# A change to a kernel

A Trainium2 kernel in raw Bass. Each change is traced through the code before it is run; then its result is given, and at the end why.

## The inputs

From the reference program:

~~~python
D_MODEL = 1024
BATCH = 1
SEQ = 1024
DEPTH = 1
CHUNK = 64
N_MEM = 256
EPS = 1e-6
GLA_HEADS = 4
GLA_DK = 64
GLA_DV = 128
GLA_WIDTH = GLA_HEADS * GLA_DV
GLA_KW = GLA_HEADS * GLA_DK
GATE_RANK = 16
GATE_TAU = 16.0
SG_WIDTH = D_MODEL - GLA_WIDTH
SG_GROUPS = 4
SG_GROUP_CH = SG_WIDTH // SG_GROUPS
SG_BLOCK = 128
X_HEADS = 4
X_HEAD_DIM = D_MODEL // X_HEADS
D_FF = -(-8 * D_MODEL // (3 * 256)) * 256
OFF_Q = 0
OFF_K = OFF_Q + GLA_KW
OFF_V = OFF_K + GLA_KW
OFF_G = OFF_V + GLA_WIDTH
OFF_A = OFF_G + GLA_WIDTH
OFF_U = OFF_A + GATE_RANK
OFF_SV = OFF_U + SG_WIDTH
D_IN = OFF_SV + SG_WIDTH
kernel_name = "hybrid_gla_gmlp_memxattn_sandwich"
_drawn_inputs = setup_inputs
def setup_inputs(seed: int = 0) -> dict:
    key = jax.random.key(seed)
    ks = jax.random.split(key, 24)
    L = DEPTH
    def w(k, shape, fan_in):
        return jax.random.normal(k, shape, jnp.float32) * (fan_in ** -0.5)
    def gain(k, shape):
        return 1.0 + 0.02 * jax.random.normal(k, shape, jnp.float32)
    def small(k, shape):
        return 0.02 * jax.random.normal(k, shape, jnp.float32)
    return {
        "x": jax.random.normal(ks[0], (BATCH, SEQ, D_MODEL), jnp.float32),
        "mem": jax.random.normal(ks[1], (BATCH, N_MEM, D_MODEL), jnp.float32),
        "norm_mix_pre": gain(ks[2], (L, D_MODEL)),
        "w_in": w(ks[3], (L, D_MODEL, D_IN), D_MODEL),
        "w_gate_up": w(ks[4], (L, GATE_RANK, GLA_KW), GATE_RANK),
        "b_gate": 0.5 + 0.1 * jax.random.normal(ks[5], (L, GLA_KW), jnp.float32),
        "gla_onorm": gain(ks[6], (L, GLA_WIDTH)),
        "sg_ln_g": gain(ks[7], (L, SG_WIDTH)),
        "sg_ln_b": small(ks[8], (L, SG_WIDTH)),
        "w_spatial": 0.5 * w(ks[9], (L, SG_GROUPS, SG_BLOCK, SG_BLOCK), SG_BLOCK),
        "b_spatial": gain(ks[10], (L, SG_GROUPS, SG_BLOCK)),
        "w_out": w(ks[11], (L, GLA_WIDTH + SG_WIDTH, D_MODEL), GLA_WIDTH + SG_WIDTH),
        "norm_mix_post": gain(ks[12], (L, D_MODEL)),
        "norm_x_pre": gain(ks[13], (L, D_MODEL)),
        "norm_mem": gain(ks[14], (L, D_MODEL)),
        "w_xq": w(ks[15], (L, D_MODEL, D_MODEL), D_MODEL),
        "w_xkv": w(ks[16], (L, D_MODEL, 2 * D_MODEL), D_MODEL),
        "w_xo": w(ks[17], (L, D_MODEL, D_MODEL), D_MODEL),
        "norm_x_post": gain(ks[18], (L, D_MODEL)),
        "norm_ffn_pre": gain(ks[19], (L, D_MODEL)),
        "w_ffn_gu": w(ks[20], (L, D_MODEL, 2 * D_FF), D_MODEL),
        "w_ffn_down": w(ks[21], (L, D_FF, D_MODEL), D_FF),
        "norm_ffn_post": gain(ks[22], (L, D_MODEL)),
    }
def setup_inputs(seed=0):
    import zlib
    import numpy as np
    out = dict(_drawn_inputs(seed))
    spreads = {}
    factors = {'gla_onorm': 5.458,
     'sg_ln_g': 8.0,
     'sg_ln_b': 8.0,
     'b_spatial': 5.197,
     'norm_mix_post': 3.613,
     'norm_x_pre': 4.205,
     'norm_mem': 2.992,
     'norm_x_post': 13.821,
     'norm_ffn_pre': 11.247,
     'norm_ffn_post': 22.961}
    for name, (base, spread) in spreads.items():
        noise = np.random.default_rng([zlib.crc32(name.encode()), seed]).standard_normal(out[name].shape)
        drawn = base * np.exp(spread * noise) if base else spread * noise
        out[name] = __import__('jax').numpy.asarray(drawn.astype(out[name].dtype))
    for name, factor in factors.items():
        out[name] = (out[name] * factor).astype(out[name].dtype)
    return out
~~~

## The kernel

This version passes the check below. Parts that the changes do not touch are left out, as marked.

~~~python
from contextlib import ExitStack
import concourse.bass as bass
from concourse import mybir
F32 = mybir.dt.float32
F32R = mybir.dt.float32r
ACT = mybir.ActivationFunctionType
ALU = mybir.AluOpType
AX = mybir.AxisListType
P = 128
EPS = 1e-6
CHUNK = 64
HEADS = 4
# ... lines 13 to 18 left out
def build(nc, x, x_t, mem, mem_t, w_in, w_a, w_gate_up, b_gate, sg_ln_g, sg_ln_b,
# ... lines 20 to 23 left out
    KT, TT, MT = D // P, T // P, NM // P
# ... lines 25 to 33 left out
    w_gu, w_down = w_ffn_gu, w_ffn_down[0]
    s_dram = nc.dram_tensor("score_weights", [8, P, 2 * CW], F32, kind="Internal").ap()
    o_dram = nc.dram_tensor("output_weights", [8, P, 2 * CW], F32, kind="Internal").ap()
    x_dram = nc.dram_tensor("residual", [TT, P, D], F32, kind="Internal").ap()
    h_dram = {name: nc.dram_tensor("hidden_" + name, [FP, P, CW], F32, kind="Internal").ap()
              for name in ("a11", "a12", "a21", "a22", "s1", "s2", "s3", "s4")}
    wd_dram = nc.dram_tensor("down_sums", [FP, P, 4, CW], F32, kind="Internal").ap()
    t_dram = [{name: nc.dram_tensor(f"block_{st}_{name}", [2, P, 2 * CW], F32, kind="Internal").ap()
               for name in ("t1", "t2", "t3", "t4")} for st in ("vg", "su")]
    CHUNKS = [("xk", 0), ("xk", 1), ("xq", 0), ("xq", 1), ("xv", 0), ("xv", 1), ("xo", 0), ("xo", 1),
              ("qk", 0), ("wo", 0), ("wo", 1),
              ("s", 0), ("s", 1), ("o", 0), ("o", 1)]
    CNO = {c: n for n, c in enumerate(CHUNKS)}
    SRC = {"xk": (w_xkv, 0), "xv": (w_xkv, 8), "xo": (w_xo, 0), "qk": (w_in, 0), "wo": (w_out, 0), "s": (s_dram, 0), "o": (o_dram, 0)}
    NPIECE = 4 * len(CHUNKS)
    NRAW, NRAW_DEEP, DEEP = 3, 7, 20
    WO0 = 4 * CNO[("wo", 0)]
    def raw_no(p):
        if WO0 <= p < WO0 + 4:
            return NRAW + p - WO0
        return p % NRAW_DEEP if p < DEEP else (p - DEEP) % NRAW
    def raw_uses(p):
        return sum(raw_no(q) == raw_no(p) for q in range(p))
    def raw_before(p):
        return max((q for q in range(p) if raw_no(q) == raw_no(p)), default=None)
    def splits(p):
        return p + 1
    NSPLIT = splits(NPIECE - 1)
    WARM = 13
    SEQ = [("p1", 0), ("p2", 0), ("p1", 1), ("p2", 1)]
    SEQ += [("p5", 0), ("p5", 1), ("p6", 0), ("p6", 1)]
    SEQ += [("p3", 0), ("p7", 0), ("p3", 1), ("p4", 0), ("p7", 1)]
    for i in range(2, FT - 1):
        SEQ += [("p1", i), ("p5", i), ("p2", i), ("p6", i), ("p4", i - 1), ("p3", i), ("p7", i)]
    i = FT - 1
    SEQ += [("p1", i), ("p5", i), ("p2", i), ("p6", i), ("p3", i), ("p7", i), ("p4", i - 1), ("p4", i)]
    PNO = {p: n for n, p in enumerate(SEQ)}
    WD_LAG = 2
    NPROD = len(SEQ)
    T_OF = {"p5": 1, "p7": 2, "p6": 3, "p4": 4}
    DOWN = ["p1", "p2", "p6", "p5", "p7", "p3", "p4"]
    A_OF = {"p1": "a11", "p2": "a12", "p6": "s2", "p5": "s1", "p7": "s3", "p3": "s4", "p4": "a22"}
    B_OF = {"p5": 0, "p7": 1, "p4": 2, "p6": 3}
    PAIRS = len(DOWN) * FP
    def pair_in_ring(m):
        return m < PAIRS - FP
    ORDER = []
    for m in range(PAIRS - FP):
        ORDER.append(m)
        if m >= 8 and m % 5 == 0 and PAIRS - FP + m // 5 - 2 < PAIRS:
            ORDER.append(PAIRS - FP + m // 5 - 2)
    assert sorted(ORDER) == list(range(PAIRS))
    POS = {m: n for n, m in enumerate(ORDER)}
    STEPS = []
    for name, b in CHUNKS:
        if name in ("xk", "xv"):
            STEPS += [(name, b, f) for f in range(4)]
        elif name == "qk":
            STEPS += [("q", 0, f) for f in range(4)]
            STEPS += [("k", 0, t) for t in range(TT)]
            STEPS += [(st, j, i) for st in ("vg", "su") for j in range(7) for i in range(4)]
        elif (name, b) == ("o", 0):
            STEPS += [("o", h, t) for h in range(2) for t in range(4)]
            STEPS += [("o", h, t) for t in range(4, TT) for h in range(2)]
        elif name != "o":
            STEPS += [(name, b, t) for t in range(TT)]
    SNO = {s: n for n, s in enumerate(STEPS)}
    def chunk_of(s):
        if s[0] in ("vg", "su"):
            return None
        return CNO[("qk", 0)] if s[0] in ("q", "k") else CNO[(s[0], s[1])]
    FIRST = {chunk_of(s): n for n, s in reversed(list(enumerate(STEPS)))}
    LAST = {chunk_of(s): n for n, s in enumerate(STEPS)}
    BLOCKS = ["p1", "p2", "p6", "p5", "p3", "p7", "p4"]
    ONTO = ("p6", "p7", "p4")
    NB = 2 * len(BLOCKS)
    VG, SU = SNO["vg", 0, 0], SNO["su", 0, 0]
    def block_end(q):
        return SNO[("vg", "su")[q // NB], q % NB // 2, 3] + 1
    SUF_AT = {VG + t: t for t in range(TT)}
# ... lines 114 to 120 stand in the diff
    MIX_TR = [SU + s for s in (21, 23, 25, 26, 30, 31, 32, 33)]
    S_NO = {"s1": 0, "s2": 1, "s4": 2, "s3": 3}
    S_MAKE_AT = {SNO["k", 0, 0]: "s1", SNO["k", 0, 2]: "s2", VG + 2: "s4"}
    S_SPLIT_AT = {SNO["k", 0, 3]: "s1", VG + 4: "s2", VG + 5: "s4", VG + 13: "s3"}
    BLOCK_AT = {SNO["k", 0, 5]: 0, SNO["k", 0, 6]: 1}
    for q in range(2, 2 * NB):
        BLOCK_AT[block_end(q) - 6 + q % 2] = q
    def freed_by(s):
        if s[0] in ("vg", "su"):
            return None
        return "dve" if s[0] in ("xk", "xq", "xv", "q", "wo", "o") else "act"
    def free_count(n, who):
        return sum(freed_by(s) == who for s in STEPS[:n + 1])
    TR_AT = {n: [] for n in range(len(STEPS) + LAG)}
    for t in range(TT):
        TR_AT[MIX_TR[t]].append(("mix", t))
        TR_AT[SNO["wo", 1, t | 1] + LAG].append(("xn2", t))
        TR_AT[SNO["s", 1, t | 1] + LAG].append(("probs", t))
        TR_AT[SNO["o", 1, t | 1 if t < 4 else t] + LAG].append(("xn3", t))
    XT_AT = dict(zip((12, 15, 25, 26, 27, 28, 30, 32), (0, 1, 6, 7, 2, 3, 4, 5)))
# ... lines 141 to 146 stand in the diff
    SPLIT_AT = {n: [] for n in range(len(STEPS))}
    for c, (name, b) in enumerate(CHUNKS):
        if c == 0:
            continue
        at = {("xq", 1): [("xq", 0, j) for j in (0, 2, 4, 6)],
              ("xv", 0): [("xq", 1, j) for j in (1, 2, 4, 5)]}.get((name, b))
        if (name, b) == ("o", 1):
            at = [("o", 0, j) for j in range(4)]
        if (name, b) == ("wo", 0):
            at = [("su", 4, 3), ("su", 5, 1), ("su", 5, 3), ("su", 6, 1)]
        if at is None:
            f, n = FIRST[c - 1], LAST[c - 1] - FIRST[c - 1] + 1
            at = [STEPS[f + (j * n) // 4] for j in range(4)]
        for j, s in enumerate(at):
            SPLIT_AT[SNO[s]].append(4 * c + j)
    JOBS = [("mem", 0), ("mem", 1)] + [("x", t) for t in range(TT)]
    JOBS += [("gla", t) for t in range(TT - 1)] + [("ln", 0), ("gla", TT - 1)] + [("ln", t) for t in range(1, TT)]
    for st in ("wo", "o"):
        for t in range(TT):
            JOBS += [(st + "_y", t), (st + "_x", t)]
    JOBS += [("ffn_y", t) for t in range(TT)]
    JNO = {j: n for n, j in enumerate(JOBS)}
    def squares(job):
        return sum(j[0] != "ln" for j in JOBS[:JNO[job] + 1])
    def stage_no(m):
        k = (m - 13) % 6
        return k if k < 3 or m < 16 else k + 3
    def stage_uses(no, m):
        return sum(stage_no(q) == no for q in range(m))
    XHS = [(n, t) for n in ("xn2", "xn3") for t in range(TT)]
    XHNO = {g: n for n, g in enumerate(XHS)}
    ctx = ExitStack()
    with ctx:
        base = (nc.sbuf_base + 63) // 64 * 64
        K = 1024
        at = {}
        pos = base
        for name, size in (("columns", 128), ("act_hi", 32 * K), ("act_lo", 32 * K), ("w_hi", 32 * K), ("w_lo", 32 * K),
                           ("raw", 12 * K), ("resid", 32 * K), ("half", 16 * K), ("tok", 8 * K),
                           ("gain", 4 * K), ("spare", 2 * K), ("small", 0)):
            at[name] = pos
            pos += size
        small = [at["small"]]
        def place(name, shape, dt, offset):
            return nc.alloc_sbuf_tensor_at(name, shape, dt, offset=offset)
        def little(name, shape, dt=F32):
            size = 4
            for s in shape[1:]:
                size *= s
            o = small[0]
            small[0] += (size + 31) // 32 * 32
            assert small[0] <= nc.sbuf_usable_end, small[0] - nc.sbuf_usable_end
            return place(name, shape, dt, o)
        act_hi = place("act_hi", [P, KT, T], F32R, at["act_hi"])
        act_lo = place("act_lo", [P, KT, T], F32R, at["act_lo"])
        w_hi = place("w_hi", [P, 2, KT, CW], F32R, at["w_hi"])
        w_lo = place("w_lo", [P, 2, KT, CW], F32R, at["w_lo"])
        raw = place("raw", [P, NRAW, 2, CW], F32, at["raw"])
        raw_act = place("raw_act", [P, KT, T], F32, at["act_hi"])
        memT_raw = place("memT_raw", [P, KT, NM], F32, at["act_hi"])
        xT_raw = place("xT_raw", [P, KT, T], F32, at["act_lo"])
        def raw_buf(p):
            no = raw_no(p)
            if WO0 <= p < WO0 + 4:
                return wo_raw[:, 2 * (p - WO0):2 * (p - WO0) + 2, :]
            return raw[:, no, :, :] if no < NRAW else raw_act[:, no - NRAW + 2, :].rearrange("p (k n) -> p k n", k=2)
        wo_raw = place("wo_raw", [P, KT, CW], F32, at["w_lo"] + 16 * K)
        b_at = [(at["raw"], at["raw"] + 4 * K), (at["raw"] + 8 * K, at["gain"]),
                (at["w_lo"], at["w_lo"] + 4 * K), (at["w_lo"] + 8 * K, at["w_lo"] + 12 * K)]
        b_hi = [place(f"b_hi{i}", [P, 2, CW], F32R, o) for i, (o, _) in enumerate(b_at)]
        b_lo = [place(f"b_lo{i}", [P, 2, CW], F32R, o) for i, (_, o) in enumerate(b_at)]
        b_raw = [place(f"b_raw{i}", [P, 2, CW], F32, o) for i, (_, o) in enumerate(b_at)]
        s_at = {"s1": at["w_lo"] + 16 * K, "s2": at["w_hi"] + 16 * K, "s3": at["w_hi"]}
        s_hi = {n: place(n + "_hi", [P, 4, CW], F32R, o)[:, :, :] for n, o in s_at.items()}
        s_lo = {n: place(n + "_lo", [P, 4, CW], F32R, o + 8 * K)[:, :, :] for n, o in s_at.items()}
        s_raw = {n: place(n + "_raw", [P, 4, CW], F32, o + 8 * K)[:, :, :] for n, o in s_at.items()}
        s_tmp = {n: place(n + "_tmp", [P, 4, CW], F32, s_at[n])[:, :, :] for n in ("s1", "s3")}
        s_hi["s4"], s_lo["s4"], s_raw["s4"] = act_hi[:, 0:4, CW:], act_lo[:, 0:4, CW:], xT_raw[:, 0:4, CW:]
        resid = place("resid", [P, TT, D], F32, at["resid"])
        kv_hi = place("kv_hi", [P, 2 * KT, NM], F32R, at["resid"])
# ... lines 227 to 239 left out
        a_rows = place("a_rows", [P, 2, P], F32, at["spare"])
# ... lines 241 to 249 left out
        VECTORS = [("mem", KT), ("mix", KT), ("x", KT), ("gla", HEADS), ("bsp", HEADS)]
# ... lines 251 to 366 left out
        stored, out_stored = [sem(f"stored{i}") for i in range(9)], sem("out_stored")
        consts = sem("consts")
# ... lines 369 to 375 left out
        squared, rstd_ready, xh_ready = sem("squared"), sem("rstd_ready"), sem("xh_ready")
        tr_done, tr_hi, tr_lo, tr_lower = sem("tr_done"), sem("tr_hi"), sem("tr_lo"), sem("tr_lower")
        mm_done, free_act, free_dve = sem("mm_done"), sem("free_act"), sem("free_dve")
# ... lines 379 to 386 left out
        b_landed, b_hi_done, b_lo_done = [sem(f"b_landed{i}") for i in range(4)], sem("b_hi_done"), sem("b_lo_done")
# ... lines 388 to 402 left out
        u2_stored, p5_stored = stored[0:2], stored[2:5]
        U2_0, P5_0 = ([16 * stage_uses(no, 32) for no in r] for r in (range(2), range(2, 5)))
        r_landed, r_stored, s_stored, pool_sums = sem("r_landed"), sem("r_stored"), sem("s_stored"), sem("pool_sums")
        wd_landed, wd_summed, wd_stored = sem("wd_landed"), sem("wd_summed"), sem("wd_stored")
        pair_landed = b_landed
# ... lines 408 to 424 left out
        def stage_of(m):
            no = stage_no(m)
            if no < 3:
                return stage[:, no, :]
            return stage_a[no - 3][:, :] if no < 6 else stage_b[:, no - 6, :]
# ... lines 430 to 441 left out
        def tr_target(g, b, hi):
            kind, i = g
            w = act_hi if hi else act_lo
            o = i * P + b * CHUNK
            return w[:, :, o:o + CHUNK]
        def tr_bank(g, b):
            return ps[:, TR + 2 * TR_PAIR[TRNO[g]] + b, :].rearrange("p (a n) -> p a n", a=KT)
        def piece_gain(p):
            name, _ = CHUNKS[p // 4]
            if name == "wo":
                return pre["gla"] if p % 4 < 2 else None
# ... lines 453 to 482 left out
        def slot_free(eng, p):
            name, b = CHUNKS[p // 4]
            if name == "wo":
                eng.wait_ge(mm_done, SNO["su", 6 if b else 3, 3] + 1)
            elif p // 4 >= 2:
                eng.wait_ge(mm_done, LAST[p // 4 - 2] + 1)
        block = ctx.enter_context(nc.Block())
        @block.sync
        def _(sp):
            xd = x[0].rearrange("(t p) d -> t p d", p=P)
            def piece(p):
# ... lines 494 to 496 left out
                if name == "wo":
                    sp.wait_ge(mm_done, SNO["su", 5 if b else 3, 3] + 1)
# ... lines 499 to 503 left out
                if name in ("s", "o") and j == 0 and b == 0:
                    for no in range(9):
                        n = stage_uses(no, 16 if name == "s" else 32)
                        if n:
                            sp.wait_ge(stored[no], 16 * n)
# ... lines 509 to 514 left out
            def block_in(q):
                st, j, h = q // NB, q % NB // 2, q % 2
                v = (4, 12)[st]
                if q >= 4:
                    sp.wait_ge(mm_done, block_end(q - 4))
# ... lines 520 to 526 left out
                sp.dma_start(b_raw[q % 4][:, :, :], src.rearrange("p (k n) -> p k n", k=2)).then_inc(b_landed[q % 4], 16)
            def mixer_blocks(first, end):
                for q in range(first, end):
                    if q == 0:
                        sp.wait_ge(mm_done, LAST[CNO[("xo", 1)]] + 1)
# ... lines 532 to 535 left out
                        for no in range(9):
                            sp.wait_ge(stored[no], 16 * stage_uses(no, 32))
                    if q == 2:
                        sp.wait_ge(mm_done, LAST[CNO[("qk", 0)]] + 1)
# ... lines 540 to 554 left out
            for p in range(2, NPIECE):
# ... lines 556 to 558 left out
                if p == 32:
                    sp.wait_ge(mm_done, SNO["xv", 1, 3] + 1)
# ... lines 561 to 565 left out
                if p == WO0 + 3:
                    mixer_blocks(26, 28)
                    sp.wait_ge(mm_done, block_end(25))
# ... lines 569 to 641 left out
            for n, m in enumerate(ORDER):
# ... lines 643 to 645 left out
                if m == 2 * FP:
                    sp.wait_ge(prod, NPROD + FP)
                    sp.wait_ge(h1_done, FT)
                    sp.wait_ge(pool_sums, 3 * FP)
                    for s, n in ((r_stored, 2 * FP), (s_stored, 2 * FP), (wd_stored, 2 * FP)):
                        sp.wait_ge(s, 16 * n)
                    for no, n in enumerate((FP, FP)):
                        sp.wait_ge(u2_stored[no], U2_0[no] + 16 * n)
                    for no, n in enumerate((8, 7, 7)):
                        sp.wait_ge(p5_stored[no], P5_0[no] + 16 * n)
                if 2 * FP < m <= 2 * FP + TT:
                    t = m - 2 * FP - 1
                    sp.dma_start(resid[:, t, :], x_dram[t]).then_inc(x_back[t], 16)
            od = out[0].rearrange("(t p) d -> t p d", p=P)
            for t in range(TT):
                for n, part in enumerate((1, 0) if t >= 4 else (0, 1)):
                    cs = slice(part * CW, (part + 1) * CW)
                    sp.wait_ge(final_ready, 2 * t + 1 + n)
                    sp.dma_start(od[t][:, cs], resid[:, t, cs]).then_inc(out_stored, 16)
            sp.wait_ge(out_stored, 32 * TT)
        @block.gpsimd
        def _(pool):
            own = [0]
            def link(ins):
                own[0] += 1
                ins.then_inc(pool_own, 1)
                pool.wait_ge(pool_own, own[0])
            pool.memset(ident[:, :], 0.0).then_inc(pool_own, 1)
            pool.memset(later[:, :], 1.0).then_inc(pool_own, 1)
            pool.memset(inchunk[:, :], 0.0).then_inc(pool_own, 1)
            pool.memset(mhalf[:, :], -0.5).then_inc(pool_own, 1)
            pool.memset(wg[:, :], 0.0).then_inc(pool_own, 1)
            own[0] = 5
            pool.wait_ge(pool_own, 5)
            pool.affine_select(out=ident[:, :], in_=ident[:, :], compare_op=ALU.not_equal, fill=1.0,
                               base=0, pattern=[[-1, P]], channel_multiplier=1).then_inc(consts, 1)
            link(pool.affine_select(out=later[:, :], in_=later[:, :], compare_op=ALU.is_gt, fill=0.0,
                                    base=0, pattern=[[-1, P]], channel_multiplier=1))
            pool.memset(later[CHUNK:P, 0:CHUNK], 0.0).then_inc(consts, 1)
            pool.memset(inchunk[0:CHUNK, 0:1], 1.0).then_inc(consts, 1)
            pool.memset(inchunk[CHUNK:P, 1:2], 1.0).then_inc(consts, 1)
            pool.wait_ge(consts, 4)
            def rstd_of(job):
                kind, t = job
                if kind == "ln":
                    pool.wait_ge(bn_ready, t + 1)
                    v, n = mv[:, t % 2, 1:2], 1
                    link(pool.tensor_scalar(var[:, 0:1], v, EPS, None, ALU.add))
                else:
                    pool.wait_ge(squared, squares(job))
                    s = squares(job) - 1
                    if kind == "gla":
                        n = 4
                        link(pool.tensor_scalar(var[:, 0:4], ss[:, s % 2, 0:4], x_eps[:, t:t + 1], None, ALU.add))
                    else:
                        n = 1
                        halves = kind in ("wo_y", "o_y") or kind == "ffn_y" and t >= 4
                        if kind == "ffn_y" and t >= 4:
                            pool.wait_ge(c22_squared, t - 3)
                        other = ssh[:, t:t + 1] if halves else ss[:, s % 2, 1:2]
                        link(pool.tensor_scalar(var[:, 0:1], ss[:, s % 2, 0:1], other, EPS,
                                                ALU.add, ALU.add))
                j = JNO[job]
                dst = rstd[:, j % 4, 0:n]
                if kind == "mem":
                    dst = mem_rstd[:, t:t + 1]
                elif kind == "x":
                    dst = x_rstd[:, t:t + 1]
                    link(pool.tensor_scalar(x_eps[:, t:t + 1], var[:, 0:1], EPS, None, ALU.mult))
                ins = pool.tensor_tensor(out=dst, in0=var[:, 0:n], in1=mhalf[:, 0:n], op=ALU.pow)
                ins.then_inc(rstd_ready, 1)
                pool.wait_ge(rstd_ready, j + 1)
            def store(n):
                o, r = divmod(n, 16)
                b, r = divmod(r, 8)
                if o:
                    pool.wait_ge(free_act, free_count(SNO["xo", b, r], "act"))
                else:
                    pool.wait_ge(free_dve, free_count(SNO["xq", b, r], "dve"))
                pool.dma_start((o_dram if o else s_dram)[4 * b + r // 2][:, r % 2 * CW:(r % 2 + 1) * CW],
                               stage_of(n)).then_inc(stored[stage_no(n)], 16)
            rstd_of(("mem", 0))
            rstd_of(("mem", 1))
# ... lines 729 to 741 stand in the diff
                t, v = t_dram[st], (4, 12)[st]
                b11, b21, b12, b22 = (w_in[v + o:v + o + 2] for o in (0, 2, 4, 6))
                dst, src, add = (("t1", b11, False), ("t3", b22, False), ("t1", b12, True), ("t2", t["t1"], False),
                                 ("t2", b22, True), ("t3", b12, True), ("t4", t["t2"], False), ("t4", b21, True))[r]
                if st or r > 1:
                    pool.wait_ge(t_summed, 128 * st + 16 * (r if r > 1 else 0))
                if add:
# ... lines 749 to 772 stand in the diff
                    pool.wait_ge(gla_ready, (t - 3) if t < TT - 1 else 5)
                elif kind == "ln" and t in (0, 1, 2, 4):
                    pool.wait_ge(gla_ready, {0: 4, 1: 6, 2: 7, 4: TT}[t])
# ... lines 776 to 783 stand in the diff
                if i < FP:
                    pool.wait_ge(h0_done, i + 1)
                    pool.dma_start(h_dram["a11"][i], u2).then_inc(u2_stored[i % 2], 16)
                    pool.wait_ge(h1_done, i + 1)
                    pool.dma_start(h_dram["a21"][i], p5).then_inc(p5_stored[i % 3], 16)
                    continue
                k = i - FP
                pool.wait_ge(u2_stored[k % 2], U2_0[k % 2] + 16 * (k // 2 + 1))
                pool.wait_ge(p5_stored[k % 3], P5_0[k % 3] + 16 * (k // 3 + 1))
                if k:
                    pool.wait_ge(r_stored, 32 * k)
                    pool.wait_ge(s_stored, 32 * k)
                pool.dma_start(r11, h_dram["a11"][k]).then_inc(r_landed, 16)
                pool.dma_start(r21, h_dram["a21"][k]).then_inc(r_landed, 16)
                pool.wait_ge(r_landed, 32 * (k + 1))
                link(pool.tensor_tensor(out=r11, in0=r11, in1=r21, op=ALU.subtract))
                pool.dma_start(h_dram["s3"][k], r11).then_inc(r_stored, 16)
                pool.wait_ge(h0_done, i + 1)
                pool.dma_start(h_dram["a12"][k], u2).then_inc(u2_stored[i % 2], 16)
                pool.wait_ge(h1_done, i + 1)
                pool.dma_start(h_dram["a22"][k], p5).then_inc(p5_stored[i % 3], 16)
                pool.tensor_tensor(out=r21, in0=r21, in1=p5, op=ALU.add).then_inc(pool_sums, 1)
                pool.tensor_tensor(out=s2b, in0=p5, in1=r11, op=ALU.subtract).then_inc(pool_sums, 1)
                pool.wait_ge(pool_sums, 3 * k + 2)
                pool.dma_start(h_dram["s1"][k], r21).then_inc(r_stored, 16)
                pool.dma_start(h_dram["s2"][k], s2b).then_inc(s_stored, 16)
                pool.tensor_tensor(out=s4b, in0=u2, in1=s2b, op=ALU.subtract).then_inc(pool_sums, 1)
                pool.wait_ge(pool_sums, 3 * k + 3)
                pool.dma_start(h_dram["s4"][k], s4b).then_inc(s_stored, 16)
            pool.wait_ge(s_stored, 32 * FP)
            pool.wait_ge(r_stored, 32 * FP)
            pool.drain()
            for t in range(TT):
                if t >= 4:
                    pool.wait_ge(final_ready, 2 * (t - 3))
                rstd_of(("ffn_y", t))
        @block.scalar
        def _(act):
            own = [0]
            def link(ins):
                own[0] += 1
                ins.then_inc(act_own, 1)
                act.wait_ge(act_own, own[0])
            memd = mem[0].rearrange("(t p) d -> t p d", p=P)
            xd = x[0].rearrange("(t p) d -> t p d", p=P)
            JUNK = ps[:, Z, :]
            def square(job, parts, junk=JUNK):
                s = squares(job) - 1
                if s >= 2:
                    prev = [j for j in JOBS if j[0] != "ln"][s - 2]
                    act.wait_ge(rstd_ready, JNO[prev] + 1)
                sc = DV ** -0.5 if len(parts) == 4 else D ** -0.5
                for i, p_ in enumerate(parts):
                    w = p_.shape[-1]
                    ins = nc.scalar.activation(junk[:, 0:w], p_, ACT.Square, scale=sc,
                                               accum_out=ss[:, s % 2, i:i + 1])
                    if i < len(parts) - 1:
                        link(ins)
                ins.then_inc(squared, 1)
                act.wait_ge(squared, s + 1)
            def in_square(g):
                kind, t = g
                act.wait_ge(tok_landed[t % 2], 16 * (1 if kind == "mem" else t // 2 + 2))
                square(g, [tok[:, t % 2, 0:CW], tok[:, t % 2, CW:D]])
                if kind == "mem" or t + 2 < TT:
                    u = t if kind == "mem" else t + 2
                    act.dma_start(tok[:, t % 2, :], xd[u]).then_inc(tok_landed[t % 2], 16)
            def tr_evac(g):
                n = TRNO[g]
                if g[0] == "xn3" and g[1] >= 4:
                    act.wait_ge(tr_lower, g[1] - 3)
                else:
                    act.wait_ge(tr_done, n + 1)
                if g[0] == "xn3":
                    t = g[1]
                    b0 = TR + 2 * TR_PAIR[n]
                    both = ps[:, b0:b0 + 2, :].rearrange("p b (a n) -> p (b a) n", a=4)
                    cols = slice(t * P, (t + 1) * P)
                    if t < 4:
                        act.wait_ge(x_back[t], 32)
# ... lines 864 to 889 left out
            def evac(n):
                kind, b, t = STEPS[n]
                if kind in ("xk", "xv"):
                    act.wait_ge(mm_done, n + 1)
                    f = 4 * b + t + (KT if kind == "xv" else 0)
                    nc.scalar.activation(kv_hi[:, f, :], bank(n, NM), ACT.Copy).then_inc(kv_hi_done, 1)
                elif kind == "xo":
                    act.wait_ge(mm_done, n + 1)
                    m = 16 + 8 * b + t
                    if stage_uses(stage_no(m), m):
                        act.wait_ge(stored[stage_no(m)], 16 * stage_uses(stage_no(m), m))
                    if m == 16:
                        act.wait_ge(mm_done, SNO["xv", 1, 3] + 1)
                    nc.scalar.activation(stage_of(m), bank(n), ACT.Copy,
                                         scale=mem_rstd[:, t % MT:t % MT + 1]).then_inc(free_act, 1)
                elif kind == "k":
                    act.wait_ge(mm_done, n + 1)
                    if t == 0:
                        act.wait_ge(consts, 6)
# ... lines 909 to 911 left out
                    nc.scalar.activation(a_rows[:, t % 2, 0:RANK], bank(n, RANK), ACT.Copy,
# ... lines 913 to 919 left out
                elif kind in ("wo", "o"):
                    act.wait_ge(mm_done, n + 1)
# ... lines 922 to 942 left out
            def block_evac(n, st, name, i):
# ... lines 944 to 947 left out
                act.wait_ge(mm_done, n + 1)
                if name == "p1":
                    if st == 0:
                        for no in range(6, 9):
                            act.wait_ge(stored[no], 16 * stage_uses(no, 32))
# ... lines 953 to 991 left out
            def readout(t):
# ... lines 993 to 999 left out
                square(("gla", t), [o_row(t, h) for h in range(HEADS)], spare[:, :])
            def block_split(q):
                act.wait_ge(b_landed[q % 4], 16 * (q // 4 + 1))
                if q >= 4:
                    act.wait_ge(mm_done, block_end(q - 4))
                elif q >= 2:
                    act.wait_ge(mm_done, LAST[CNO[("qk", 0)]] + 1)
# ... lines 1007 to 1026 left out
            def ring_in(n):
# ... lines 1028 to 1030 left out
                else:
                    act.wait_ge(mm_done, LAST[CNO[("o", 0)]] + 1)
# ... lines 1033 to 1056 left out
            def sum34_in(t):
                cols = slice((t - 4) * P, (t - 3) * P)
                act.wait_ge(s4_sum, t - 3)
                act.wait_ge(mm_done, len(STEPS))
# ... lines 1061 to 1095 left out
            def xt_split(k):
# ... lines 1097 to 1101 left out
                else:
                    for no in range(3, 6):
                        act.wait_ge(stored[no], 16 * stage_uses(no, 16))
# ... lines 1105 to 1117 left out
            for n in range(len(STEPS)):
# ... lines 1119 to 1150 left out
                for t in X_SQUARE.get(n, ()):
# ... lines 1152 to 1213 left out
        def _(dve):
# ... lines 1215 to 1310 left out
            def evac(n):
# ... lines 1312 to 1317 left out
                elif kind == "xq":
                    dve.wait_ge(mm_done, n + 1)
                    dve.wait_ge(mem_rows_ready, 2)
                    m = 8 * b + t
                    if stage_uses(stage_no(m), m):
                        dve.wait_ge(stored[stage_no(m)], 16 * stage_uses(stage_no(m), m))
                    nc.vector.tensor_tensor(stage_of(m), bank(n), mem_rows, ALU.mult).then_inc(free_dve, 1)
                elif kind == "q":
                    pair, hf = 1 - t // 2, t % 2
                    dve.wait_ge(mm_done, n + 1)
# ... lines 1328 to 1360 left out
                elif kind == "s":
                    dve.wait_ge(mm_done, n + 1)
# ... lines 1363 to 1382 left out
            def block_add(n, st, name, i):
# ... lines 1384 to 1387 left out
                dve.wait_ge(mm_done, n + 1)
# ... lines 1389 to 1415 left out
            def gated(t):
                dve.wait_ge(rstd_ready, JNO["gla", t] + 1)
                dve.wait_ge(g_ready, t + 1)
                r = rstd[:, JNO["gla", t] % 4, :]
# ... lines 1420 to 1490 left out
            def scan(t):
                dve.wait_ge(u_done, t + 1)
                if t == 0:
                    dve.wait_ge(consts, 7)
# ... lines 1495 to 1605 left out
            for n in range(len(STEPS)):
# ... lines 1607 to 1632 left out
                if n in BN_AT:
                    moments(BN_AT[n])
# ... lines 1635 to 1645 left out
                if n == 5:
                    dve.wait_ge(consts, 1)
# ... lines 1648 to 1656 left out
                if STEPS[n] == ("xo", 1, 7):
                    dve.wait_ge(ws_landed, 16)
                    nc.vector.memset(wsT[CHUNK:P, :, 0:CHUNK], 0.0).then_inc(ws_ready, 1)
                if STEPS[n] == ("q", 0, 0):
                    link(nc.vector.tensor_scalar(mix_neg[:, :], pre["mix"][:, 0:4], -1.0, None, ALU.mult))
                if STEPS[n] == ("q", 0, 2):
                    dve.wait_ge(part_landed, 16)
                    dve.wait_ge(mm_done, SNO["q", 0, 1] + 1)
# ... lines 1665 to 1750 left out
        def _(pe):
# ... lines 1752 to 1756 left out
            def transposes(g):
# ... lines 1758 to 1774 left out
                for j, s in enumerate(tr_source(g)):
# ... lines 1776 to 1780 left out
                    for b in range(2):
                        rows = slice(b * CHUNK, (b + 1) * CHUNK)
                        ins = nc.tensor.transpose(ps[:, bank0 + b, j * CHUNK:(j + 1) * CHUNK], s[rows, :],
                                                  ident[rows, rows])
                ins.then_inc(tr_done, 1)
            def linear(n, t, w=CW, off=0):
# ... lines 1787 to 1796 left out
                ins.then_inc(mm_done, 1)
            def turn_gate(t):
                pe.wait_ge(a_read, t + 1)
                nc.tensor.transpose(a_psum(t), a_rows[:, t % 2, :], ident[:, :]).then_inc(a_turned, 1)
            def gate(t):
                if t == 0:
                    pe.wait_ge(small_landed, 16 * 2)
                    pe.wait_ge(consts, 7)
# ... lines 1805 to 1809 left out
            pe.wait_ge(consts, 1)
            for _ in range(WARM):
                nc.tensor.matmul(ps[:, O, 0:P], ident[:, :], ident[:, :], start=True, stop=True)
            def first_keys(n, t):
# ... lines 1814 to 1835 left out
                ins.then_inc(mm_done, 1)
# ... lines 1837 to 1847 left out
            def update(t):
# ... lines 1849 to 1858 left out
                for pr in range(2):
                    for cc, h in ((0, 2 * pr), (0, 2 * pr + 1), (1, 2 * pr), (1, 2 * pr + 1)):
                        cp = slice(CHUNK * cc, CHUNK * (cc + 1))
# ... lines 1862 to 1866 left out
            def readout(t):
                pe.wait_ge(state_ready, t + 1)
                for pr in range(2):
                    for cc, h in ((0, 2 * pr), (0, 2 * pr + 1), (1, 2 * pr), (1, 2 * pr + 1)):
                        hp = slice(DK * (h % 2), DK * (h % 2) + DK)
                        cs = CW + KW + P * pr + CHUNK * cc
                        ins = nc.tensor.matmul(o_psum(slice(CHUNK * cc, CHUNK * (cc + 1)), h),
                                               resid[hp, t, cs:cs + CHUNK],
# ... lines 1875 to 1887 left out
            def block_product(n, st, j, i):
# ... lines 1889 to 1891 left out
                if name == "p1":
                    if st:
                        pe.wait_ge(xx_act, 8 + i + 1)
                    elif i < MM_BANKS:
                        last = max(m for m in range(n) if m < VG and m % MM_BANKS == i)
# ... lines 1897 to 1911 left out
                need = {"p6": "s2", "p5": "s1", "p3": "s4", "p7": "s3"}.get(name)
# ... lines 1913 to 1927 left out
                ins.then_inc(mm_done, 1)
            for n, (kind, b, t) in enumerate(STEPS):
# ... lines 1930 to 1956 left out
                elif kind in ("xk", "xv"):
# ... lines 1958 to 1963 left out
                    ins.then_inc(mm_done, 1)
                elif kind == "xq":
# ... lines 1966 to 1976 left out
                    ins.then_inc(mm_done, 1)
                elif kind == "xo":
# ... lines 1979 to 1987 left out
                    ins.then_inc(mm_done, 1)
                elif kind == "q":
# ... lines 1990 to 1998 left out
                    ins.then_inc(mm_done, 1)
# ... lines 2000 to 2007 left out
                else:
                    first = {"wo": "mix", "s": "xn2", "o": "probs"}.get(kind)
# ... lines 2010 to 2012 left out
            def product(n):
# ... lines 2014 to 2050 left out
                b = {"p2": z, "p5": y, "p3": y}.get(kind, x)
# ... lines 2052 to 2098 left out
def kernel(**inputs):
# ... lines 2100 to 2105 left out
    inputs = dict(inputs)
# ... lines 2107 to 2134 left out
~~~

## The check

Each version is built for the chip and then run in the instruction-level simulator with its race detector on. The run must end, and the outputs must be finite and agree with the reference within bounds. A version can fail by a data race, a semaphore race, a deadlock, NaN or inf, wrong values, a read of memory that it has not written, or a refusal by the build. The simulator fills memory that was never written with NaN and refuses most reads of bytes that still belong to an earlier tile.

## Change 1, to the kernel above

~~~diff
--- before.py
+++ after.py
@@ -114,7 +114,7 @@
     KV_AT = dict(zip([VG + s for s in (9, 12, 15, 18, 26, 29, 32, 35)], range(TT)))
     O_AT = {n + 2: t for n, t in KV_AT.items()}
     GLA_AT = dict(zip([VG + s for s in (20, 21, 22, 23, 30, 33, 36, 39)], range(TT)))
-    BN_AT = dict(zip([SU + s for s in (8, 10, 12, 14, 25, 26, 27, 28)], range(TT)))
+    BN_AT = dict(zip([SU + s for s in (8, 9, 11, 12, 25, 26, 27, 28)], range(TT)))
     LN_AT = {n + 1: t for n, t in BN_AT.items()}
     SG_AT = dict(zip([SU + s for s in (18, 19, 20, 21, 28, 29, 30, 31)], range(TT)))
     MIX_AT = {n + (t < 4): t for n, t in SG_AT.items()}
@@ -141,6 +141,7 @@
     XT_NO = {k: n for n, k in enumerate(XT_AT.values())}
     XT_BEFORE = dict(zip((10, 12, 14, 16, 18, 20, 22, 24), XT_AT.values()))
     X_SQUARE = {24: (0,), 26: (1,), 48: (2,), 49: (3, 4), 50: (5, 6), 51: (7,)}
+    X_SUMMED = 50
     TRS = [g for n in sorted(TR_AT) for g in TR_AT[n]]
     TRNO = {g: n for n, g in enumerate(TRS)}
     TR_PAIR = [0 if kind == "mix" else (i + 1) % 2 if kind == "xn3" else (n + 1) % 2 for n, (kind, i) in enumerate(TRS)]
@@ -729,13 +730,6 @@
             for r, src in ((0, w_gate_up[0]), (CHUNK, b_gate[0:1, :])):
                 pool.dma_start(wg[r:r + src.shape[0], :], src).then_inc(small_landed, 16)
             at_step = {SNO["xo" if n >= 16 else "xq", n % 16 // 8, n % 8]: n for n in range(32)}
-            for n in range(len(STEPS)):
-                for t in X_SQUARE.get(n, ()):
-                    rstd_of(("x", t))
-                if n in at_step:
-                    store(at_step[n])
-            for no in range(9):
-                pool.wait_ge(stored[no], 16 * stage_uses(no, 32))
             def rows(ap):
                 return ap.rearrange("j p n -> p j n")
             def block_sum(st, r):
@@ -749,24 +743,35 @@
                     pool.dma_start(rows(t[dst]), rows(src), accum_op=ALU.add).then_inc(t_summed, 16)
                 else:
                     pool.dma_start(rows(t[dst]), rows(src)).then_inc(t_summed, 16)
-            block_sum(0, 0)
-            block_sum(0, 1)
-            pool.memset(a_rows[:, :, :], 0.0).then_inc(consts, 1)
-            pool.wait_ge(consts, 5)
-            pool.memset(a_rows[:, :, CHUNK:CHUNK + 1], 1.0).then_inc(consts, 1)
-            pool.wait_ge(consts, 6)
+            for n in range(len(STEPS)):
+                if n == X_SUMMED:
+                    for no in range(9):
+                        pool.wait_ge(stored[no], 16 * stage_uses(no, 32))
+                    pool.memset(a_rows[:, :, :], 0.0).then_inc(consts, 1)
+                    pool.wait_ge(consts, 5)
+                    pool.memset(a_rows[:, :, CHUNK:CHUNK + 1], 1.0).then_inc(consts, 1)
+                    pool.wait_ge(consts, 6)
+                    block_sum(0, 0)
+                    block_sum(0, 1)
+                for t in X_SQUARE.get(n, ()):
+                    rstd_of(("x", t))
+                if n in at_step:
+                    store(at_step[n])
             pool.wait_ge(squared, squares(("x", 7)))
             pool.memset(state[:, 1, 1, :, :], 0.0).then_inc(consts, 1)
             pool.wait_ge(consts, 7)
+            def pieces(q):
+                pool.wait_ge(b_landed[q % 4], 16 * (q // 4 + 1))
             for r in range(2, 6):
                 block_sum(0, r)
+            pieces(5)
+            block_sum(0, 6)
             pool.wait_ge(xt_landed[3], 48)
+            pool.wait_ge(mm_done, VG + 8)
             pool.tensor_tensor(out=s_raw["s3"], in0=s_raw["s3"], in1=s_tmp["s3"],
                                op=ALU.subtract).then_inc(s3_made, 1)
-            for r in range(6, 8):
-                block_sum(0, r)
-            for r in range(3):
-                block_sum(1, r)
+            pieces(7)
+            block_sum(0, 7)
             for job in JOBS[10:JNO["ffn_y", 0]]:
                 kind, t = job
                 if kind == "gla" and t >= 4:
@@ -776,8 +781,9 @@
                 elif kind == "ln":
                     pool.wait_ge(ln_ready, {3: 1, 5: 2, 6: 3, 7: 4}[t])
                 rstd_of(job)
-                for r, q in {0: ((3, 9),), 2: ((4, 11),), 3: ((5, 13), (6, 15)), 4: ((7, 17),)}.get(t, ()) if kind == "gla" else ():
-                    pool.wait_ge(b_landed[q % 4], 16 * (q // 4 + 1))
+                for r, q in {0: ((0, 9), (1, 9)), 1: ((2, 9),), 2: ((3, 11),), 3: ((4, 13), (5, 15)),
+                             4: ((6, 17),), 5: ((7, 19),)}.get(t, ()) if kind == "gla" else ():
+                    pieces(q)
                     block_sum(1, r)
             for i in range(FT):
                 u2, p5 = u2b[i % 2], p5b[i % 3]
~~~

### Trace

1. Hunks in order.
- `BN_AT`: `moments(t)` for t = 1, 2, 3 moves from SU+10, 12, 14 to SU+9, 11, 12, and `LN_AT` follows one step later. Touches `bn_ready`, `mv[:, t % 2]`, `rstd[:, j % 4]`, `ln_ready`.
- `X_SUMMED = 50`: new constant.
- Pool: the step loop moves below the definition of `block_sum`.
- Pool: the `stored` waits, both `a_rows` memsets (`consts` 5, 6) and `block_sum(0, 0)`, `(0, 1)` move into the loop at n = 50, memsets first.
- Pool: new `pieces(q)` waits on `b_landed`; `pieces(5)` and `block_sum(0, 6)` go ahead of the s3 subtract; new `wait_ge(mm_done, VG + 8)`; `pieces(7)` precedes `block_sum(0, 7)`. Touches `t_dram`, `t_summed`.
- Pool: all eight `block_sum(1, r)` now sit behind the gla jobs.

2. Step numbers. xk 0-7, xq 8-23, xv 24-31, xo 32-47, q 48-51, k 52-59, VG = 60, SU = 88. NB = 14, and `block_end(q)` = 60 + 4·(q//2) + 4 for q < 14. `BLOCK_AT[block_end(q) - 6 + q % 2]` gives q5 at 67, q7 at 71, q9 at 75, q11 at 79.

3. Do the `stored` waits at n = 50 wait for stores not yet issued? `at_step` ends at SNO["xo", 1, 7] = 47, so all 32 `store` calls precede n = 50. The totals `16 * stage_uses(no, 32)` are reachable there.

4. Do the earlier `a_rows` memsets hit live bytes in `spare`? `rstd_of(("x", 5..7))` and `block_sum(0, 0)`, `(0, 1)` now come after them instead of before. ACT's x squares use the default `junk=JUNK` in PSUM and read `tok`. `spare` as junk appears in the gla `readout`, after ACT's `wait_ge(consts, 6)` at step 52. The `stored` waits come directly before the first memset. Other placements in `spare` are left out. `consts` runs 4 → 5 → 6 → 7 (`state` memset), each followed by a wait.

5. Source and order for `block_sum(0, r)`. r0 and r1 copy from `w_in` into t1 and t3 without a wait. r2 waits `t_summed` ≥ 32, which needs both. Each later r waits 16·r, the total of all DMAs issued. r6 waits 96 and writes t4 from t2, finished at r4 (80). The chain stays serial.

6. `block_sum(1, 0)` and `(1, 1)`: `128 * st + 16 * (r if r > 1 else 0)` is 128 for both, meeting the eight st 0 DMAs. r2 waits 160, r7 waits 240. The map issues r 0 to 7 in order at t = 0, 0, 1, 2, 3, 3, 4, 5, so no value is skipped.

7. Can `pieces(q)` be met by a wrong increment? `pieces(5)` waits `b_landed[1]` ≥ 32, `pieces(7)` waits `b_landed[3]` ≥ 32, `pieces(9)` `b_landed[1]` ≥ 48, `pieces(19)` `b_landed[3]` ≥ 80. The Trainium skill, DMA: Bandwidth & Descriptors, warns that two DMAs in flight on one semaphore can fill each other's count. Here block q+4 is issued only after `sp.wait_ge(mm_done, block_end(q - 4))`, which follows the products that consumed block q. One DMA per slot is in flight, and the values match those of `block_split`.

8. Cycle through `pieces(5)`? SP issues block 5 after `mm_done` ≥ block_end(1) = 64. Block 5 is p6, loaded from t2, complete at r4 (80), issued before `pieces(5)`. Steps up to 63 need the x rstds and `consts` 6 and 7, all earlier on Pool. No cycle.

9. Cycle through `mm_done` ≥ VG + 8 = 68? This needs steps 60-67 (p1, p2). s3 is needed by p7, j = 5, steps 80-83, and is split at VG + 13 = 73. Steps to 67 do not need `s3_made`. The `xt_landed[3]` wait is kept, so the subtract only gains a wait.

10. `pieces(7)`: SP needs block_end(3) = 68 and t1 (r2). Block 7 is split at 71. r7 then finishes t4, needed by p4 blocks 12 and 13, issued after block_end(8) = 80. Pool then enters gla 0, whose rstd `gated(0)` needs at `GLA_AT` 80. Blocks 8-11 need t3 at most (r5), so steps up to 80 proceed.

11. st 1 deadlines. Blocks 14-17 (p1, p2) come straight from `w_in`. Block 18 is p6 and needs t2 of su, r4 (208). Its split is at block_end(18) − 6 = 100 − 6 = 94.
- r4 and r5 come at gla 3 (`gated(3)` is at step 83), after `pieces(13)` and `pieces(15)`. Block 13 needs block_end(9) = 80 and t4 of vg (128, issued in step 10). Block 15 needs block_end(11) = 84. Both need only steps well below 94.
- r6 comes at gla 4 (`gated(4)` is at step 90) after `pieces(17)`, which needs block_end(13) = 88.
- r7 comes at gla 5 (`gated(5)` is at step 93) after `pieces(19)`. Block 19 needs block_end(15) = 92 and t2 (r4, already issued). SP issues in order of q, and blocks 18 and 19 need nothing beyond 208.
- t4 of su is needed by blocks 26 and 27, split at 110 and 111.
Pool then reaches gla 6 (`gated(6)` is at step 96). Gla t ≤ 3 does not depend on blocks above 15, so `pieces(9)` (needs 72) and `pieces(11)` (needs 76) close as well. SP's `t_summed` waits are left out; the increment order r0 to r7 is unchanged.

12. `BN_AT`: moments at 96, 97, 99, 100 for t = 0 to 3, normalisation at 97, 98, 100, 101. Pool order is gla 6, ln 0, gla 7, ln 1. Is `mv[:, 0]` overwritten by moments(2) at 99 before it is read? Pool reads it in ln 0, and DVE's normalisation of t = 0 at step 97 depends on that rstd. `mv[:, 1]` is written at 97 and again at 100, with the normalisation of t = 1 at 98 in between. Each reuse has the earlier tile's normalisation strictly ahead in step order.

13. Cycle between ln 1 and gla 7? The normalisation of t = 1 at step 98 needs Pool's ln 1, which follows gla 7. Gla 7 needs ACT's `squared` for readout 7 and `gla_ready` ≥ 5. KV_AT(7) = 95, O_AT(7) = 97, while GLA_AT(7) = VG + 39 = 99. Ln 1 waits `gla_ready` ≥ 6 by `{0: 4, 1: 6, 2: 7, 4: TT}`, that is `gated(5)` at step 93, which is met. Ln 2 needs 7 (`gated(6)`, step 96). The square of gla 7 belongs to ACT's `readout(t)`. If ACT places it by O_AT it comes at 97, ahead of 98. If it places it by GLA_AT it comes at 99, and ACT would then need a DVE product of step 98 or later to close a cycle. The loop lines deciding this are left out.

14. Are the su outputs ready? Moments(1) at SU+9 and (3) at SU+12 read block sums. The su blocks finish over j = 0 to 6 at four steps each, and tile 0 keeps SU+8, the start of j = 2 (i = 0). Tile i is touched by p6 at SU+8+i: 96, 97, 98, 99. The new steps 96, 97, 99, 100 are each at or after these. The body of `moments` and its position relative to `block_add` are left out.

15. Weighing. The printed lines show no unordered access, no skipped semaphore value and no cycle. The riskiest printed new access is the earlier `pool.memset(a_rows[:, :, :], 0.0)`, closed by `pool.wait_ge(stored[no], 16 * stage_uses(no, 32))` just ahead of it. The open risks are the tighter `BN_AT` schedule against gla 7 (deadlock) and against unseen waits in `moments` (race). The forecast is a pass.

Verdict before the run: it passes the check (chance of passing: 66 in 100).

### Result

The version passed the check. It also gave the right result on a Trainium2 chip.

## Why change 1 passed

A near version failed with a data race:

~~~text
RaceCondition: Single-core race (core 0)
WRITE(a_rows_98) without proper synchronization with prior op READ(stage_94) that updates stored2 to 80, but this WRITE only waited on stored2 >= 64. The prior op is SDMA packets on SWDGE queue 0 (qPoolDynamic) engines 0,1,2,3,4,5,6,7,8,9,10,11,12,13,14,15 (#29 on engine 0).
Prior Instruction I-1060 :  PL DMACopy wait:S[free_act]>=12 out=[dt.float32@output_weights_set+655872:[[1024, 128], [1, 512]]] in=[dt.float32@stage_94_set+1024:[[1536, 128], [1, 512]]] queue=qPoolDynamic mode=Copy oob_is_err=True cce_op=AluOpType.bypass single_packet=False ant_dge_precooked=False  update:S[stored2]+=16
[cut]
~~~

From that version to this one:

~~~diff
--- before.py
+++ after.py
@@ -746,4 +746,6 @@
             for n in range(len(STEPS)):
                 if n == X_SUMMED:
+                    for no in range(9):
+                        pool.wait_ge(stored[no], 16 * stage_uses(no, 32))
                     pool.memset(a_rows[:, :, :], 0.0).then_inc(consts, 1)
                     pool.wait_ge(consts, 5)
@@ -756,6 +758,4 @@
                 if n in at_step:
                     store(at_step[n])
-            for no in range(9):
-                pool.wait_ge(stored[no], 16 * stage_uses(no, 32))
             pool.wait_ge(squared, squares(("x", 7)))
             pool.memset(state[:, 1, 1, :, :], 0.0).then_inc(consts, 1)
~~~

The riskiest move is `pool.memset(a_rows[:, :, :], 0.0)` going into the step loop at `X_SUMMED = 50`. The message shows that `a_rows_98` shares bytes with `stage_94`, the buffer that `store(n)` reads by DMA. The placement of `stage` is left out, so the overlap comes from the message.

All 32 stores are issued by step 47, but issue is not completion. The Trainium skill, DMA: Bandwidth & Descriptors, says a kernel's only ordering for a DMA is its completion semaphore at the full increment.

`stage_no(m)` is 2 for m = 3, 9, 15, 21, 27, so `stage_uses(2, 32)` is 5 and the full count is 80. The racing DMA waits `free_act` >= 12 and writes `output_weights`: m = 27, the fifth use. In the near version the `stored` waits stood after the loop, so the memset was ordered only behind `stored2 >= 64`, likely inherited from ACT's `wait_ge(stored[stage_no(m)], 16 * stage_uses(stage_no(m), m))` for m = 27.

This version puts `pool.wait_ge(stored[no], 16 * stage_uses(no, 32))` directly ahead of the memset; the kernel before the change also had these waits ahead of it, with `block_sum(0, 0)` and `block_sum(0, 1)` in between. That gives `stored2` >= 80. On a chip, the near version could store zeros into `o_dram` (not run).

The trace in hindsight. The forecast was right. Steps 3, 4 and 15 decided it: the `stored` waits stand before the memset and are reachable, since the last store is at step 47. The trace never named `stage` as the buffer under `a_rows`; that placement is left out.

Step 7 holds. `block_in` makes SP wait for `block_end(q)` before it issues block q+4, and those products use the halves that `block_split(q)` makes after its wait on `b_landed`, so block q has landed before the next DMA on its slot starts. PE's wait on the split is among the lines left out.

Steps 8, 10, 11, 13 and 14 rested on left-out lines (block sources, SP's `t_summed` waits, `readout` placement, `moments`). The run settles them: no deadlock between ln 1 and gla 7, no race from `BN_AT`.

To carry over. When a write into reused SBUF space moves earlier, move with it the full-count completion waits of every DMA that reads those bytes under another name; a DMA issued earlier on the same queue has not necessarily finished reading.
